# A change to a kernel

A Trainium2 kernel in raw Bass. Each change is traced through the code before it is run; then its result is given, and at the end why.

## The inputs

From the reference program:

~~~python
D_MODEL = 1024
BATCH = 1
SEQ = 512
DEPTH = 2
GRID_W = 64
CTX_LEN = 256
A_HEADS = 12
A_NOPE = 64
A_ROPE = 32
A_QK = A_NOPE + A_ROPE
A_V = 64
A_Q_RANK = 256
A_KV_RANK = 128
F_GROUPS = 4
F_CH = 64
F_WIDTH = F_GROUPS * F_CH
Q_END = A_Q_RANK
KV_END = Q_END + A_KV_RANK
R_END = KV_END + A_ROPE
A_IN = R_END + F_WIDTH
A_MIX = A_HEADS * A_V + F_WIDTH
C_HEADS = 16
C_DH = 64
C_WIDTH = C_HEADS * C_DH
WIN_R = 8
WIN_C = 16
D_FF = 2816
N_EXPERTS = 8
TOP_K = 2
D_FF_EXPERT = 1408
ROPE_THETA = 10000.0
EPS = 1e-6
Q_BLOCK = 128
kernel_name = "hybrid_mla_fourier_natten_moe_dit"
_drawn_inputs = setup_inputs
def setup_inputs(seed: int = 0) -> dict:
    key = jax.random.key(seed)
    ks = iter(jax.random.split(key, 32))
    ne, no = (DEPTH + 1) // 2, DEPTH // 2
    def nrm(shape, scale):
        return jax.random.normal(next(ks), shape, jnp.float32) * scale
    def gain(shape):
        return 1.0 + nrm(shape, 0.05)
    D = D_MODEL
    return {
        "x": nrm((BATCH, SEQ, D), 1.0),
        "c": nrm((BATCH, D), 1.0),
        "ctx": nrm((BATCH, CTX_LEN, D), 1.0),
        "c_ctx": nrm((D,), 1.0),
        "w_mod": nrm((DEPTH, D, 6 * D), D ** -0.5),
        "b_mod": nrm((DEPTH, 6 * D), 0.01),
        "norm_g": gain((DEPTH, 2, D)),
        "a_w_in": nrm((ne, D, A_IN), D ** -0.5),
        "a_g_cq": gain((ne, A_Q_RANK)),
        "a_g_ckv": gain((ne, A_KV_RANK)),
        "a_w_uq": nrm((ne, A_Q_RANK, A_HEADS * A_QK), A_Q_RANK ** -0.5),
        "a_w_ukv": nrm((ne, A_KV_RANK, A_HEADS * (A_NOPE + A_V)), A_KV_RANK ** -0.5),
        "a_g_q": gain((ne, A_QK)),
        "a_g_k": gain((ne, A_QK)),
        "a_w_out": nrm((ne, A_MIX, D), A_MIX ** -0.5),
        "f_w_gate": nrm((ne, D, D_FF), D ** -0.5),
        "f_w_up": nrm((ne, D, D_FF), D ** -0.5),
        "f_w_down": nrm((ne, D_FF, D), D_FF ** -0.5),
        "c_w_in": nrm((no, D, 3 * C_WIDTH), D ** -0.5),
        "c_g_q": gain((no, C_DH)),
        "c_g_k": gain((no, C_DH)),
        "c_rpb": nrm((no, C_HEADS, 2 * WIN_R - 1, 2 * WIN_C - 1), 0.2),
        "c_w_out": nrm((no, C_WIDTH, D), C_WIDTH ** -0.5),
        "m_w_router": nrm((no, D, N_EXPERTS), D ** -0.5),
        "m_w_gate": nrm((no, N_EXPERTS, D, D_FF_EXPERT), D ** -0.5),
        "m_w_up": nrm((no, N_EXPERTS, D, D_FF_EXPERT), D ** -0.5),
        "m_w_down": nrm((no, N_EXPERTS, D_FF_EXPERT, D), D_FF_EXPERT ** -0.5),
    }
def setup_inputs(seed=0):
    import zlib
    import numpy as np
    out = dict(_drawn_inputs(seed))
    spreads = {}
    factors = {'a_g_cq': 8.0,
     'a_g_ckv': 2.822,
     'a_g_q': 4.584,
     'a_g_k': 3.912,
     'c_g_q': 3.952,
     'c_g_k': 8.0,
     'c_rpb': 3.691}
    for name, (base, spread) in spreads.items():
        noise = np.random.default_rng([zlib.crc32(name.encode()), seed]).standard_normal(out[name].shape)
        drawn = base * np.exp(spread * noise) if base else spread * noise
        out[name] = __import__('jax').numpy.asarray(drawn.astype(out[name].dtype))
    for name, factor in factors.items():
        out[name] = (out[name] * factor).astype(out[name].dtype)
    return out
~~~

## The kernel

This version passes the check below. Parts that the changes do not touch are left out, as marked.

~~~python
from contextlib import ExitStack
import numpy as np
import concourse.bass as bass
from concourse import mybir
F32 = mybir.dt.float32
F32R = mybir.dt.float32r
I32 = mybir.dt.int32
ALU = mybir.AluOpType
ACT = mybir.ActivationFunctionType
AX = mybir.AxisListType.X
ds = bass.ds
P = 128
D = 1024
KC = D // P
SEQ, CTX = 512, 256
T = SEQ + CTX
GRID_W, ROWS = 64, 8
EPS = 1e-6
A_HEADS, A_NOPE, A_ROPE, A_QK = 12, 64, 32, 96
A_QR, A_KVR = 256, 128
PAIRS0, PAIRS1 = A_HEADS // 2, 8
DH = 64
# ... lines 23 to 27 left out
BLK = 256
# ... lines 29 to 42 left out
LO0, USED0 = 4, 1
# ... lines 44 to 47 left out
def plan():
    at, u, f = {}, [0, 0, 0], [0, 0, 0]
# ... lines 50 to 56 left out
        at[name] = At(list(u), list(f))
# ... lines 58 to 60 left out
AT = plan()
NORM_AT = {"n0": 0, "n1": 1, "n2": 4, "n3": 5}
# ... lines 63 to 66 left out
def _build(nc, io, ctx, stop_after):
    def sem(name):
        return ctx.enter_context(nc.semaphore(name))
    at = [(nc.sbuf_base + 63) // 64 * 64]
    def place(name, shape, dt, offset=None):
        size = int(np.prod(shape[1:])) * 4
        off = at[0] if offset is None else offset
        t = nc.alloc_sbuf_tensor_at(name, shape, dt, offset=off)
        if offset is None:
            at[0] += (size + 31) // 32 * 32
        return t
# ... lines 78 to 86 left out
    ones = place("ones", [P, P], F32)
# ... lines 88 to 92 left out
    eps = place("eps", [P, 3], F32)
# ... lines 94 to 102 left out
    res = place("res", [P, KC, T], F32)
# ... lines 104 to 111 left out
    def bank(b, a, n):
        return PS[:, b, a:a + n]
# ... lines 114 to 145 left out
    pt0_start = b0.at
    pt0 = [b0.pair(f"pt0_{i}", [P, T]) for i in range(2)]
    b0.at = pt0_start
# ... lines 149 to 151 left out
    b0.at = pt0_start + 4 * T * 4
# ... lines 153 to 163 left out
    pt1_start = b1.at
    pt1 = [b1.pair(f"pt1_{i}", [P, 5 * P]) for i in range(2)]
    b1.at = pt1_start
    qx1 = b1("qx1", [P, SEQ])
    rk1 = b1("rk1", [P, T])
    b1.at = pt1_start + 4 * 5 * P * 4
    sq1 = b1("sq1", [P, T])
    sqq1 = b1("sqq1", [P, SEQ])
    asm = Area(max(b0.at, b1.at))
# ... lines 173 to 182 left out
    f_ = Area(x_start)
    xg = f_.pair("xg", [P, KC, BLK])
    hx = [f_(f"hx{i}", [P, BLK]) for i in range(3)]
    sg = [f_(f"sg{i}", [P, BLK]) for i in range(3)]
    hb = [f_.pair(f"hb{i}", [P, BLK]) for i in range(3)]
    fn_sq = [f_(f"fn_sq{i}", [P, SEQ]) for i in range(2)]
    fn_rs = f_("fn_rs", [P, SEQ])
    fn_z = [f_(f"fn_z{i}", [P, SEQ]) for i in range(2)]
    fn_x = [f_(f"fn_x{i}", [P, BLK]) for i in range(2)]
# ... lines 192 to 197 stand in the diff
    tri = f_("tri", [P, P])
    iot = f_("iot", [P, BLK])
    ltj = f_("ltj", [P, 8, 8])
    itn = f_("itn", [P, COLS])
    lg = f_("lg", [P, 4, 8])
    r64 = f_("r64", [P, 4, 8, 8])
    r64b = f_("r64b", [P, 4, 8, 8])
    rank = f_("rank", [P, 4, 8])
    seltok = f_("seltok", [P, 4, 8])
# ... lines 207 to 222 left out
    gm = f_("gm", [P, 4, BLK], F32R)
    gt = f_("gt", [P, 2, SEQ], F32R)
    wslot = f_("wslot", [P, 2])
    yx = [f_(f"yx{i}", [P, D]) for i in range(2)]
    yhl = f_.pair("yhl", [P, 2, D])
    assert max(f_.at, asm.at, o0.at, ap_.at, a0t.at) <= nc.sbuf_usable_end, (
        f_.at, asm.at, o0.at, ap_.at, a0t.at, nc.sbuf_usable_end)
# ... lines 230 to 241 left out
    used = [sem(f"used{i}") for i in range(3)]
    nr = [sem(f"norm_{w}") for w in ("sq", "sum", "std", "rstd", "z", "x", "hi", "lo")]
# ... lines 244 to 251 left out
    a_sem[1]["sadd"], a_sem[1]["bias"] = sem("a1_sadd"), sem("a1_bias")
    s_zero = sem("s_zero")
    ff = {n: {w: sem(f"{n}_{w}") for w in ("hm", "sg", "hh", "h")} for n in ("mlp", "exp")}
    y_evac = sem("y_evac")
# ... lines 256 to 267 left out
    PHASES = {n: k for k, n in enumerate((
        "mods0", "norm0", "ain", "lat", "four", "att0", "split0", "out0", "mlp", "mods1", "norm1",
# ... lines 270 to 277 left out
    CONSTS = (("ident", ident), ("ones", ones), ("cond", cond), ("bmod", bmod), ("ng", ng), ("gcol", gcol),
              ("ones96", ones96), ("ones64", ones64), ("onesr", onesr), ("half2", half2), ("hl_sum", hl_sum), ("eps", eps), ("qtab", qtab),
              ("ktab", ktab), ("xT", res))
    E_CONSTS = (("wr", wr), ("tri", tri), ("iot", iot), ("ltj", ltj), ("itn", itn), ("erow", erow))
    @block.sync
    def _(sp):
# ... lines 284 to 302 left out
        def load_list(name, rows, slots):
            base = AT[name].u
            for n, row in enumerate(rows):
                if n >= slots:
                    for r in range(3):
                        sp.wait_ge(lo_ready[r], LO0 + base[r] + n - slots + 1)
# ... lines 309 to 319 left out
        def load_chunks(g0, row0, base):
            for c in range(EX_CHUNKS):
                sp.wait_ge(lo_ready[2], g0 + (base[2] + c + LO0 - (1 if c < 2 else 2)))
# ... lines 323 to 328 left out
        sp.wait_ge(s_phase, 4 * (PHASES["mlp"] + 1))
        load_mods(1)
        slots_split(AT["pr1"].u)
        base = AT["pr1"].u
        for n in range(PAIRS1):
            if n >= 2:
                for r in range(3):
                    sp.wait_ge(lo_ready[r], LO0 + base[r] + n - 1)
# ... lines 337 to 341 left out
            sp.dma_start(biasb[:, :, :], io["bias"][n]).then_inc(a_sem[1]["bias"], 16)
# ... lines 343 to 349 left out
        with sp.Fori(0, ITEMS) as it:
            live = sp.value_load(tabi[0:1, 0, ds(it, 1)], min_val=0, max_val=1)
            row = sp.value_load(tabi[0:1, 1, ds(it, 1)], min_val=0, max_val=TR_END - EX_CHUNKS)
# ... lines 353 to 355 left out
        sp.dma_start(io["out"], res[:, :, 0:SEQ]).then_inc(s_out, 16)
        sp.wait_ge(s_out, 16)
    def hi_unit(act, r, src, cols, s, n_full, n_used):
        act.wait_ge((raw_full + [m_full3])[s], n_full * 16)
        act.wait_ge(used[r], n_used + USED0)
        act.activation(whi[r][:, 0:cols], src, ACT.Copy).then_inc(hi_ready[r], 1)
    def lo_unit(dve, r, src, cols, n):
        dve.wait_ge(hi_ready[r], n)
        dve.tensor_tensor(wlo[r][:, 0:cols], src, whi[r][:, 0:cols].bitcast(F32), ALU.subtract
                          ).then_inc(lo_ready[r], 1)
    def norm_pe(pe, nb, n, sq):
        SQ, SUM = nr[:2]
        for k in range(KC):
            pe.wait_ge(SQ, nb * 8 + (k + 1))
            for a, b in pieces(n):
                ins = pe.matmul(slot(3, a, b), ones[:, :], sq[k % 2][:, a:b], start=k == 0, stop=k == KC - 1)
            ins.then_inc(SUM, 1)
    def norm_act(act, nb, src, n, sq, rs, z, xf, cols, dst_hi):
        SQ, SUM, STD, RSTD, Z, X, HI, LO = nr
        for k in range(KC):
            if k >= 2:
                act.wait_ge(SUM, nb * 8 + (k - 1))
            act.activation(sq[k % 2][:, 0:n], src(k), ACT.Square).then_inc(SQ, 1)
        act.wait_ge(SUM, nb * 8 + 8)
        act.activation(rs[:, 0:n], slot(3, 0, n), ACT.Sqrt, bias=eps[:, 0:1], scale=1.0 / D).then_inc(STD, 1)
        for k in range(KC):
            act.wait_ge(Z, nb * 8 + (k + 1))
            if dst_hi is None:
                if k >= 2:
                    act.wait_ge(e_sem["xt"], k - 1)
            elif k >= 2:
                act.wait_ge(LO, nb * 8 + (k - 1))
            parts = cols(k)
            for a, b, scale, shift in parts:
                ins = act.activation(xf[k % 2][:, a:b], z[k % 2][:, a:b], ACT.Identity, bias=shift, scale=scale)
            ins.then_inc(X, 1)
            if dst_hi is not None:
                act.wait_ge(X, nb * 8 + (k + 1))
                act.activation(dst_hi(k), xf[k % 2][:, 0:n], ACT.Copy).then_inc(HI, 1)
    def norm_dve(dve, nb, src, n, rs, z, xf, dst_hi, dst_lo):
        SQ, SUM, STD, RSTD, Z, X, HI, LO = nr
        dve.wait_ge(STD, nb + 1)
        dve.reciprocal(rs[:, 0:n], rs[:, 0:n]).then_inc(RSTD, 1)
        dve.wait_ge(RSTD, nb + 1)
        for k in range(KC + 1):
            if k < KC:
                if k >= 2:
                    dve.wait_ge(X, nb * 8 + (k - 1))
                dve.tensor_tensor(z[k % 2][:, 0:n], src(k), rs[:, 0:n], ALU.mult).then_inc(Z, 1)
            if k >= 1 and dst_lo is not None:
                dve.wait_ge(HI, nb * 8 + k)
                dve.tensor_tensor(dst_lo(k - 1), xf[(k - 1) % 2][:, 0:n], dst_hi(k - 1).bitcast(F32),
                                  ALU.subtract).then_inc(LO, 1)
    def res_all(k):
        return res[:, k, :]
    def res_lat(k):
        return res[:, k, 0:SEQ]
    def res_block(t):
        return lambda k: res[:, k, ds(t * BLK, BLK)]
    def cols_all(l):
        return lambda k: [(0, SEQ, nsc[:, l, 0, k, 0:1], mods[:, l, k, 0:1]),
                          (SEQ, T, nsc[:, l, 0, k, 1:2], mods[:, l, k, 1:2])]
    def cols_block(t):
# ... lines 419 to 425 stand in the diff
            pe.wait_ge(F["h"], g0 + (c + 1))
            if c == 0:
                y_wait()
            first, last = y_start and c == 0, y_stop and c == EX_CHUNKS - 1
            if ymode == "channels":
                h = [t[:, 0:N] for t in hb[c % 3]]
                for m in range(KC):
                    o = bank(m // 2, (m % 2) * BLK, N)
                    for n, (a, b) in enumerate(((0, 0), (0, 1), (1, 0))):
                        ins = pe.matmul(o, (whi, wlo)[a][2][:, m * P:(m + 1) * P], h[b],
                                        start=first and n == 0 and m % 2 == 0, stop=last and n == 2,
                                        skip_group_check=True)
            else:
                for j in range(N // P):
                    for q in range(2):
                        ins = mm3(pe, bank(2 * j + q, 0, 512), [t[:, j * P:(j + 1) * P] for t in hb[c % 3]],
                                  [t[2][:, q * 512:(q + 1) * 512] for t in (whi, wlo)], first, last)
            ins.then_inc(used[2], 1)
        for c in range(EX_CHUNKS):
            pe.wait_ge(F["hm"], g0 + (c + 1))
            for r in range(2):
# ... lines 447 to 460 stand in the diff
                    item * [4, 4, 3][c % 3] + (at_.f[c % 3] + c // 3 + 1), g0 + (at_.u[r] + c))
        hi(0, 0)
        hi(1, 0)
        then()
        for c in range(EX_CHUNKS):
            if c < EX_CHUNKS - 1:
                hi(0, c + 1)
            act.wait_ge(used[1], g0 + (at_.u[1] + c + 1 + USED0))
            act.activation(sg[c % 3][:, 0:N], bank(4 + c % 3, 0, N), ACT.Silu).then_inc(F["sg"], 1)
            if c < EX_CHUNKS - 1:
                hi(1, c + 1)
# ... lines 472 to 478 stand in the diff
        lo(0, 0)
        lo(1, 0)
        then()
        for c in range(EX_CHUNKS):
            if c < EX_CHUNKS - 1:
                lo(0, c + 1)
            dve.wait_ge(F["sg"], g0 + (c + 1))
            dve.tensor_tensor(hx[c % 3][:, 0:N], sg[c % 3][:, 0:N], bank(4 + c % 3, BLK, N), ALU.mult
                              ).then_inc(F["hm"], 1)
            if c < EX_CHUNKS - 1:
                lo(1, c + 1)
            dve.wait_ge(F["hh"], g0 + (c + 1))
# ... lines 491 to 496 stand in the diff
        n = UNITS[l][r]
        hi_unit(act, r, raw[s][:, r, 0:n], n, s, fills + 1, i + AT[("pr0", "pr1")[l]].u[r])
    def pair_lo(dve, l, i, s, fills, r):
        n = UNITS[l][r]
        lo_unit(dve, r, raw[s][:, r, 0:n], n, i + (AT[("pr0", "pr1")[l]].u[r] + 1))
    def steps_of(l):
        out = []
        for h in range(2):
            if l == 0:
# ... lines 506 to 552 left out
    def att_act(act, l, i, nxt):
# ... lines 554 to 558 left out
        def out(j):
            h, b = steps[j][:2]
            act.wait_ge(A["o"], i * J + (j + 1 + npt))
            act.activation(mix[h * 64:(h + 1) * 64, ds(i, 1), b * P:(b + 1) * P],
                           slot(j % 4, 768, 896)[h * 64:(h + 1) * 64, :], ACT.Copy).then_inc(A["oev"], 1)
        for j in range(J + 3):
            if j >= 3:
                out(j - 3)
            if j < J:
# ... lines 568 to 572 left out
                if l == 0:
                    a = 0 if b < 4 else 512
                    act.activation(p[j % 2][:, 0:n], slot(j % 4, a, a + n), ACT.Exp, bias=nneg[:, c:c + 1],
                                   scale=rq[:, h * 6 + b:h * 6 + b + 1], accum_out=rsum[:, c:c + 1]
                                   ).then_inc(A["exp"], 1)
                else:
                    act.activation(p[j % 2][:, 0:n], p[j % 2][:, 0:n], ACT.Exp, bias=nneg[:, c:c + 1],
# ... lines 580 to 588 left out
    def att_dve(dve, l, i, nxt):
# ... lines 590 to 594 left out
        def turned(j):
            n = len(steps[j][2]) * P
            dve.wait_ge(A["hi"], i * J + (j + 1))
            dve.tensor_tensor(pt[j % npt][1][:, 0:n], slot(j % 4, 0, n), pt[j % npt][0][:, 0:n].bitcast(F32),
                              ALU.subtract).then_inc(A["lo"], 1)
        for j in range(J + 2):
            if j < J:
# ... lines 602 to 605 left out
                if l == 0:
# ... lines 607 to 609 left out
                    dve.tensor_scalar(nneg[:, c:c + 1], nmax[:, c:c + 1], rq[:, h * 6 + b:h * 6 + b + 1], -1.0,
                                      ALU.mult, ALU.mult).then_inc(A["neg"], 1)
                else:
                    if j == 0:
                        dve.wait_ge(A["bias"], i * 16 + 16)
# ... lines 615 to 628 left out
            if j < J:
                dve.wait_ge(A["exp"], i * J + (j + 1))
                dve.reciprocal(rinv[:, c:c + 1], rsum[:, c:c + 1]).then_inc(A["inv"], 1)
            if J - 2 <= j <= J and nxt:
                pair_lo(dve, l, *nxt, ROLE_ORDER[j - J + 2])
    def att_pool(pool, l, i):
# ... lines 635 to 638 left out
        for j in range(J):
            n = len(steps[j][2]) * P
            pool.wait_ge(A["inv"], i * J + (j + 1))
            pool.tensor_tensor(p[j % 2][:, 0:n], p[j % 2][:, 0:n],
                               rinv[:, j % 8:j % 8 + 1].broadcast_to([P, n]), ALU.mult).then_inc(A["p"], 1)
# ... lines 644 to 663 left out
    def norm_act_first(act, nb):
        for k in range(KC):
            if k >= 2:
                act.wait_ge(nr[1], nb * 8 + (k - 1))
            act.activation(fn_sq[k % 2][:, :], res_lat(k), ACT.Square).then_inc(nr[0], 1)
        act.wait_ge(nr[1], nb * 8 + 8)
        act.activation(fn_rs[:, :], slot(3, 0, SEQ), ACT.Sqrt, bias=eps[:, 0:1], scale=1.0 / D).then_inc(nr[2], 1)
    def turned_hi(act, k):
        act.wait_ge(e_sem["xt"], k + 1)
        act.activation(xt[0][:, :, k * P:(k + 1) * P], bank(k % 4, 0, 512).rearrange("p (b c) -> p b c", b=4),
                       ACT.Copy).then_inc(e_sem["xthi"], 1)
# ... lines 675 to 679 left out
    def _(pe):
        for r in range(3):
            pe.sem_inc(used[r], USED0)
# ... lines 683 to 685 left out
        def mods_pe(l):
# ... lines 687 to 693 left out
            with pe.Fori(0, N_MOD // 4) as j:
                for b in range(3):
                    pe.wait_ge(m_row, j * 3 + (12 * l + b + 1))
                    for q in range(4):
# ... lines 698 to 704 left out
                        ins.then_inc(used[r], 1)
# ... lines 706 to 709 left out
        def linear(nm, subs, x, n, before):
            for m in range(subs):
                r, t = m % 3, m // 3
                pe.wait_ge(lin_evac, before + m + 1)
                pe.wait_ge(lo_ready[r], LO0 + AT[nm].u[r] + t + 1)
# ... lines 715 to 718 left out
                ins.then_inc(used[r], 1)
# ... lines 720 to 749 left out
        pe.drain().then_inc(used[0], 1)
        pe.wait_ge(falo, 6)
        for u in range(4):
# ... lines 753 to 760 left out
            ins.then_inc(used[r], 1)
# ... lines 762 to 769 left out
        ins.then_inc(used[2], 1)
        phase_end(pe, "four")
        def pair0(i, nxt):
# ... lines 773 to 778 left out
            ins.then_inc(used[1], 1)
# ... lines 780 to 793 left out
            queries(1).then_inc(used[0], 1)
# ... lines 795 to 804 left out
            ins.then_inc(used[2], 1)
# ... lines 806 to 812 left out
                    pe.wait_ge(A["kx"], i * 2 + 2)
                if j == 3:
                    pe.wait_ge(A["rqs"], i + 1)
                    pe.wait_ge(A["vlo"], i + 1)
                if j == 6:
                    pe.wait_ge(A["klo"], i * 2 + 2)
                    pe.wait_ge(A["qlo"], i * 2 + 2)
            att_pe(pe, 0, i, before)
        pairs(pe, 0, pair0)
        phase_end(pe, "att0")
# ... lines 823 to 834 stand in the diff
        norm_pe(pe, NORM_AT["n2"], T, sqb)
        phase_end(pe, "norm1")
        def pair1(i, nxt):
            A, u = a_sem[1], AT["pr1"].u
            def project(r, slot_, n, ks):
                for k in ks:
                    for a, b in pieces(n):
                        ins = mm3(pe, slot(slot_, a, b), [w[r][:, k * P:(k + 1) * P] for w in (whi, wlo)],
                                  [x[:, k, a:b] for x in xn], k == 0, k == KC - 1)
# ... lines 844 to 846 left out
            project(1, 1, T, range(KC)).then_inc(used[1], 1)
# ... lines 848 to 853 left out
            project(0, 2, SEQ, range(2, KC)).then_inc(used[0], 1)
            pe.wait_ge(lo_ready[2], i + (u[2] + LO0 + 1))
            project(2, 3, T, range(KC)).then_inc(used[2], 1)
# ... lines 857 to 882 left out
        norm_pe(pe, NORM_AT["n3"], SEQ, fn_sq)
        pe.wait_ge(E["in"], 16 * len(E_CONSTS))
        for k in range(KC):
            pe.wait_ge(nr[5], (NORM_AT["n3"]) * 8 + k + 1)
            if k >= 4:
                pe.wait_ge(E["xtlo"], k - 3)
            for b in range(4):
                ins = pe.transpose(bank(k % 4, b * P, P), xfm[k % 2][:, b * P:(b + 1) * P], ident[:, :])
            for b in range(4):
                ins = pe.matmul(bank(5, b * 8, 8), xfm[k % 2][:, b * P:(b + 1) * P], wr[:, k, :],
# ... lines 893 to 895 left out
        for b in range(4):
            for b2 in range(b + 1):
                ins = pe.matmul(bank(4, b * 8, 8), (tri if b2 == b else ones)[:, :], seltok[:, b2, :],
                                start=b2 == 0, stop=b2 == b)
        for b2 in range(4):
            ins = pe.matmul(bank(4, 32, 8), ones[:, :], seltok[:, b2, :], start=b2 == 0, stop=b2 == 3)
        ins.then_inc(E["pos"], 1)
        phase_end(pe, "router")
        def gather(g):
            pe.wait_ge(E["gm"], g + 1)
            for k in range(KC):
                pe.wait_ge(E["xlo"], g * 8 + (k + 1))
                for b in range(4):
                    for w in range(2):
                        ins = pe.matmul(bank(5 + k % 3, 0, BLK), xt[w][:, b, k * P:(k + 1) * P], gm[:, b, :],
                                        start=b == 0 and w == 0, stop=b == 3 and w == 1)
                ins.then_inc(E["gmt"], 1)
        def item(it, N):
            J = N // P
            pe.wait_ge(E["xlo"], it * 8 + 11)
            for j in range(J):
                for b in range(4):
                    ins = pe.matmul(bank(5, j, 1), gm[:, b, j * P:(j + 1) * P].bitcast(F32),
# ... lines 919 to 941 left out
    def _(act):
# ... lines 943 to 947 left out
        act.activation(scond_hl[:, :, 0:2], scond[:, :, :], ACT.Copy).then_inc(s_scond, 1)
        def mods_act(l):
            name = ("md0", "md1")[l]
            u, f = AT[name].u, AT[name].f + [4 * l]
            with act.Fori(0, N_MOD // 4) as j:
                for b in range(3):
# ... lines 954 to 959 left out
                    act.activation(mrow[b][:, :], bank(b, 0, 512), ACT.Copy).then_inc(m_row, 1)
        mods_act(0)
        phase_end(act, "mods0")
        norm_act(act, 0, res_all, T, sqb, rstd, zb, xfb, cols_all(0), lambda k: xn[0][:, k, :])
        phase_end(act, "norm0")
        def linear_hi(nm, m):
            r, t = m % 3, m // 3
            hi_unit(act, r, raw[t][:, r, :], U, t, AT[nm].f[t] + 1, AT[nm].u[r] + t)
        for m in range(3):
            linear_hi("ain", m)
        for m in range(6):
            if m + 3 < 6:
                linear_hi("ain", m + 3)
            act.wait_ge(used[m % 3], USED0 + AT["ain"].u[m % 3] + m // 3 + 1)
            act.activation(plat[:, m, :], slot(m % 4, 0, T), ACT.Copy).then_inc(lin_evac, 1)
        phase_end(act, "ain")
        SQ, SUM, STD, X, HI, LO, KR = c_sem
        for kc in range(2):
            act.activation(l0_sq[:, kc, :], plat[:, kc, :], ACT.Square).then_inc(SQ, 1)
        act.activation(l0_x[:, 0, :], plat[:, 2, :], ACT.Square).then_inc(SQ, 1)
        act.activation(sqr[:, :], plat[:, 3, :], ACT.Square)
        act.wait_ge(SUM, 1)
        act.activation(l0_rs[:, 0, :], slot(0, 0, T), ACT.Sqrt, bias=eps[:, 0:1], scale=1.0 / A_QR).then_inc(STD, 1)
        act.wait_ge(SUM, 2)
        act.activation(l0_rs[:, 1, :], slot(1, 0, T), ACT.Sqrt, bias=eps[:, 0:1], scale=1.0 / A_KVR).then_inc(STD, 1)
        for n, (dst, src) in enumerate(((cq[0][:, 0, :], l0_t[:, 0, :]), (cq[0][:, 1, :], l0_t[:, 1, :]),
                                        (ckv[0][:, :], l0_x[:, 1, :]))):
            act.wait_ge(X, n + 1)
            act.activation(dst, src, ACT.Copy).then_inc(HI, 1)
        phase_end(act, "lat")
        fa, fahi, falo, fev, fhi, flo = f_sem
        for ch in range(2):
            act.activation(ff_hl[0][:, ch, :], plat[:, 4 + ch, :], ACT.Copy).then_inc(fhi, 1)
        for m in range(3):
            linear_hi("four", m)
        for tb in range(6):
            act.wait_ge(fa, tb + 1)
            act.activation(four_a[0][:, tb, :], slot(tb % 4, 0, 512), ACT.Copy).then_inc(fahi, 1)
        for m in range(3, 6):
            linear_hi("four", m)
        act.wait_ge(used[2], USED0 + AT["four"].u[2] + 2)
        for ch in range(2):
            act.activation(mix0[:, 6 + ch, :], slot(ch, 0, T), ACT.Copy)
        phase_end(act, "four")
        def pair0(i, nxt):
            A, u = a_sem[0], AT["pr0"].u
            act.wait_ge(used[1], i + (u[1] + USED0 + 1))
            act.activation(sqk0[:, :], slot(2, 0, T), ACT.Square).then_inc(A["ksq"], 1)
            act.wait_ge(A["qm"], i + 1)
            act.activation(sqq0[:, 0, :], slot(0, 0, T), ACT.Square).then_inc(A["qsq"], 1)
            act.wait_ge(A["qx"], i * 2 + 1)
            act.activation(q0[0][:, 0, :], qx0[0][:, :], ACT.Copy).then_inc(A["qhi"], 1)
            act.wait_ge(A["ks"], i + 1)
            act.activation(rk0[:, :], slot(3, 0, T), ACT.Sqrt, bias=eps[:, 0:1], scale=1.0 / A_QK
                           ).then_inc(A["kstd"], 1)
            act.wait_ge(used[0], i + (u[0] + USED0 + 1))
            act.activation(sqq0[:, 1, :], slot(1, 0, T), ACT.Square).then_inc(A["qsq"], 1)
            act.wait_ge(used[2], i + (u[2] + USED0 + 1))
            act.activation(rqs[:, 0:12], slot(3, 1000, 1012), ACT.Sqrt, bias=eps[:, 1:2]).then_inc(A["rqs"], 1)
            act.activation(v0[0][:, :, :], slot(3, 0, T), ACT.Copy).then_inc(A["vhi"], 1)
            for h in range(2):
# ... lines 1021 to 1023 left out
                act.activation(k0[0][:, h, :], kx0[h][:, :], ACT.Copy).then_inc(A["khi"], 1)
            act.wait_ge(A["qx"], i * 2 + 2)
            act.activation(q0[0][:, 1, :], qx0[1][:, :], ACT.Copy).then_inc(A["qhi"], 1)
            att_act(act, 0, i, nxt)
        for r in ROLE_ORDER:
            pair_hi(act, 0, 0, 0, AT["pr0"].f[0], r)
        pairs(act, 0, pair0)
        phase_end(act, "att0")
        for k in range(KC):
            act.activation(mix0_hl[0][:, k, :], mix0[:, k, :], ACT.Copy).then_inc(mx_hi, 1)
        phase_end(act, "split0")
# ... lines 1035 to 1046 stand in the diff
        norm_act(act, NORM_AT["n2"], res_all, T, sqb, rstd, zb, xfb, cols_all(1), lambda k: xn[0][:, k, :])
        phase_end(act, "norm1")
        def pair1(i, nxt):
            A, u = a_sem[1], AT["pr1"].u
            act.wait_ge(used[1], i + (u[1] + USED0 + 1))
            act.activation(sq1[:, :], slot(1, 0, T), ACT.Square).then_inc(A["ksq"], 1)
            act.wait_ge(A["ks"], i + 1)
            act.activation(rk1[:, :], slot(0, 0, T), ACT.Sqrt, bias=eps[:, 0:1], scale=1.0 / DH
                           ).then_inc(A["kstd"], 1)
            act.wait_ge(used[0], i + (u[0] + USED0 + 1))
            act.activation(sqq1[:, :], slot(2, 0, SEQ), ACT.Square).then_inc(A["qsq"], 1)
            act.wait_ge(A["kx"], i + 1)
            act.activation(k1[0][:, :], rk1[:, :], ACT.Copy).then_inc(A["khi"], 1)
            act.wait_ge(A["qx"], i + 1)
            for h in range(2):
                rows = slice(h * 64, h * 64 + 64)
                ins = act.activation(q1[0][rows, h, :], qx1[rows, :], ACT.Copy)
            ins.then_inc(A["qhi"], 1)
            act.wait_ge(used[2], i + (u[2] + USED0 + 1))
            act.activation(sq1[:, :], slot(3, 0, T), ACT.Copy).then_inc(A["vc"], 1)
            act.wait_ge(A["rq"], i + 1)
            act.activation(rqs[:, 0:8], slot(2, 1000, 1008), ACT.Sqrt, bias=eps[:, 2:3]).then_inc(A["rqs"], 1)
            act.wait_ge(A["vt"], i + 1)
            act.activation(v1[0][:, :, :], slot(3, 0, T), ACT.Copy).then_inc(A["vhi"], 1)
# ... lines 1071 to 1075 left out
        for k in range(KC):
            act.activation(mix1_hl[0][:, k, :], mix1[:, k, :], ACT.Copy).then_inc(mx_hi, 1)
# ... lines 1078 to 1082 left out
        n3 = NORM_AT["n3"]
        norm_act_first(act, n3)
        for k in range(KC):
            act.wait_ge(nr[4], n3 * 8 + k + 1)
            if k >= 2:
                act.wait_ge(E["xt"], k - 1)
            a, b, scale, shift = cols_moe(k)[0]
            act.activation(xfm[k % 2][:, :], fn_z[k % 2][:, :], ACT.Identity, bias=shift, scale=scale
                           ).then_inc(nr[5], 1)
# ... lines 1092 to 1097 left out
        def gathered_hi(g, ks):
            for k in ks:
                act.wait_ge(E["gmt"], g * 8 + (k + 1))
                act.activation(xg[0][:, k, :], bank(5 + k % 3, 0, BLK), ACT.Copy).then_inc(E["xhi"], 1)
        def item(it, N):
            J = N // P
            def turned_selection():
                act.wait_ge(E["sc"], it + 1)
                for j in range(J):
                    ins = act.activation(gt[:, j, :], bank(7 - j, 0, 512), ACT.Copy)
                ins.then_inc(E["gt"], 1)
            ffn_act(act, "exp", it * EX_CHUNKS, it, AT["exp"], N, turned_selection)
            act.wait_ge(used[2], it * EX_CHUNKS + (AT["exp"].u[2] + USED0 + EX_CHUNKS))
            for part in range(2):
                yb, j, a, b = y_part(J, part)
                act.activation(yx[part][:, a:b], yb, ACT.Copy, scale=wslot[:, j:j + 1]).then_inc(E["yx"], 1)
                act.wait_ge(E["yx"], it * 2 + (part + 1))
                act.activation(yhl[0][:, j, a:b], yx[part][:, a:b], ACT.Copy).then_inc(E["yhi"], 1)
                gathered_hi(it + 1, range(2) if part == 0 else range(2, KC))
        gathered_hi(0, range(KC))
        items(act, item)
        phase_end(act, "moe")
    @block.vector
    def _(dve):
# ... lines 1122 to 1124 left out
        for n in ("mlp", "exp"):
            dve.sem_inc(ff[n]["hm"], 2)
        dve.sem_inc(y_evac, 1)
# ... lines 1128 to 1172 left out
        link(dve.tensor_scalar(csg[:, :], qtab[:, :], gcol[:, 3:4], None, ALU.mult))
        dve.wait_ge(STD, 1)
        link(dve.reciprocal(l0_rs[:, 0, :], l0_rs[:, 0, :]))
        dve.wait_ge(STD, 2)
        link(dve.reciprocal(l0_rs[:, 1, :], l0_rs[:, 1, :]))
# ... lines 1178 to 1180 left out
        for src, g, rs, dst, hi, lo in vals:
            dve.scalar_tensor_tensor(out=dst, in0=src, scalar=gcol[:, g:g + 1], in1=rs, op0=ALU.mult,
                                     op1=ALU.mult).then_inc(X, 1)
        for n, (src, g, rs, dst, hi, lo) in enumerate(vals):
            dve.wait_ge(HI, n + 1)
            dve.tensor_tensor(lo, dst, hi.bitcast(F32), ALU.subtract).then_inc(LO, 1)
        phase_end(dve, "lat")
        fa, fahi, falo, fev, fhi, flo = f_sem
        for ch in range(2):
            dve.wait_ge(fhi, ch + 1)
            dve.tensor_tensor(ff_hl[1][:, ch, :], plat[:, 4 + ch, :], ff_hl[0][:, ch, :].bitcast(F32),
                              ALU.subtract).then_inc(flo, 1)
        for m in range(3):
            linear_lo("four", m)
        for tb in range(6):
            dve.wait_ge(fahi, tb + 1)
            dve.tensor_tensor(four_a[1][:, tb, :], slot(tb % 4, 0, 512), four_a[0][:, tb, :].bitcast(F32),
                              ALU.subtract).then_inc(falo, 1)
# ... lines 1199 to 1201 left out
        def pair0(i, nxt):
            A, u = a_sem[0], AT["pr0"].u
            def queries(h):
                dve.wait_ge(A["qsq"], i * 2 + (h + 1))
                dve.tensor_tensor(qx0[h][:, :], slot(h, 0, T), csg[:, :], ALU.mult).then_inc(A["qx"], 1)
# ... lines 1207 to 1209 left out
            dve.reciprocal(rk0[:, :], rk0[:, :]).then_inc(A["rk"], 1)
            dve.wait_ge(A["rk"], i + 1)
            for h in range(2):
# ... lines 1213 to 1215 left out
                dve.scalar_tensor_tensor(out=kx0[h][0:64, :], in0=slot(2, 0, T)[rows, :], scalar=gcol[rows, 4:5],
                                         in1=rk0[rows, :], op0=ALU.mult, op1=ALU.mult).then_inc(A["kx"], 1)
                if h == 0:
                    dve.tensor_tensor(kx0[0][64:128, :], krope[0:64, :], rk0[0:64, :], ALU.mult).then_inc(A["kd"], 1)
            queries(1)
            for h in range(2):
                dve.wait_ge(A["khi"], i * 2 + (h + 1))
                dve.tensor_tensor(k0[1][:, h, :], kx0[h][:, :], k0[0][:, h, :].bitcast(F32), ALU.subtract
                                  ).then_inc(A["klo"], 1)
            dve.wait_ge(A["rqs"], i + 1)
            dve.reciprocal(rq[:, 0:12], rqs[:, 0:12]).then_inc(A["rqd"], 1)
            dve.wait_ge(A["vhi"], i + 1)
            dve.tensor_tensor(v0[1][:, :, :], slot(3, 0, T), v0[0][:, :, :].bitcast(F32), ALU.subtract
# ... lines 1229 to 1235 left out
        for k in range(KC):
            dve.wait_ge(mx_hi, k + 1)
            dve.tensor_tensor(mix0_hl[1][:, k, :], mix0[:, k, :], mix0_hl[0][:, k, :].bitcast(F32), ALU.subtract)
        phase_end(dve, "split0")
        def out_dve(nm, l, parts):
            for m in range(3):
                linear_lo(nm, m)
            for m in range(8):
                dve.wait_ge(used[m % 3], USED0 + AT[nm].u[m % 3] + m // 3 + 1)
                for n, (a, b, s) in enumerate(parts):
                    ins = dve.scalar_tensor_tensor(out=res[:, m, a:b], in0=slot(m % 4, a, b),
                                                   scalar=mods[:, l, 2 * KC + m, s:s + 1], in1=res[:, m, a:b],
                                                   op0=ALU.mult, op1=ALU.add)
                ins.then_inc(lin_evac, 1)
                if m + 3 < 8:
                    linear_lo(nm, m + 3)
        out_dve("out0", 0, [(0, SEQ, 0), (SEQ, T, 1)])
        for dst, src in ((nscr, nsc[:, 0, 1, :, :]), (nshr, mods[:, 0, 3 * KC:4 * KC, :]),
                         (ngtr, mods[:, 0, 5 * KC:6 * KC, :])):
# ... lines 1255 to 1271 stand in the diff
        norm_dve(dve, NORM_AT["n2"], res_all, T, rstd, zb, xfb, lambda k: xn[0][:, k, :], lambda k: xn[1][:, k, :])
        phase_end(dve, "norm1")
        for t in q1:
            dve.tensor_copy(t[64:128, 0, :].rearrange("p (a b) -> p a b", b=64),
                            ones64[64:128, 0:64].unsqueeze(1).broadcast_to([64, 8, 64]))
            ins = dve.tensor_copy(t[0:64, 1, :].rearrange("p (a b) -> p a b", b=64),
                                  ones64[0:64, 64:128].unsqueeze(1).broadcast_to([64, 8, 64]))
        ins.then_inc(s_zero, 1)
        dve.wait_ge(s_zero, 1)
        def pair1(i, nxt):
# ... lines 1282 to 1284 left out
            dve.reciprocal(rk1[:, :], rk1[:, :]).then_inc(A["rk"], 1)
            dve.wait_ge(A["rk"], i + 1)
            dve.scalar_tensor_tensor(out=rk1[:, :], in0=slot(1, 0, T), scalar=gcol[:, 7:8], in1=rk1[:, :],
                                     op0=ALU.mult, op1=ALU.mult).then_inc(A["kx"], 1)
            dve.wait_ge(A["qsq"], i + 1)
            dve.tensor_scalar(qx1[:, :], slot(2, 0, SEQ), gcol[:, 6:7], None, ALU.mult).then_inc(A["qx"], 1)
            dve.wait_ge(A["khi"], i + 1)
            dve.tensor_tensor(k1[1][:, :], rk1[:, :], k1[0][:, :].bitcast(F32), ALU.subtract).then_inc(A["klo"], 1)
            dve.wait_ge(A["qhi"], i + 1)
            for h in range(2):
                rows = slice(h * 64, h * 64 + 64)
                ins = dve.tensor_tensor(q1[1][rows, h, :], qx1[rows, :], q1[0][rows, h, :].bitcast(F32), ALU.subtract)
            ins.then_inc(A["qlo"], 1)
            dve.wait_ge(A["rqs"], i + 1)
            dve.reciprocal(rq[:, 0:8], rqs[:, 0:8]).then_inc(A["rqd"], 1)
            dve.wait_ge(A["vhi"], i + 1)
            dve.tensor_tensor(v1[1][:, :, :], slot(3, 0, T), v1[0][:, :, :].bitcast(F32), ALU.subtract
# ... lines 1302 to 1308 left out
        for k in range(KC):
            dve.wait_ge(mx_hi, KC + k + 1)
            dve.tensor_tensor(mix1_hl[1][:, k, :], mix1[:, k, :], mix1_hl[0][:, k, :].bitcast(F32), ALU.subtract)
# ... lines 1312 to 1315 left out
        n3 = NORM_AT["n3"]
        dve.wait_ge(nr[2], n3 + 1)
        link(dve.reciprocal(fn_rs[:, :], fn_rs[:, :]))
        def turned_lo(k):
            dve.wait_ge(E["xthi"], k + 1)
            dve.tensor_tensor(xt[1][:, :, k * P:(k + 1) * P], bank(k % 4, 0, 512).rearrange("p (b c) -> p b c", b=4),
                              xt[0][:, :, k * P:(k + 1) * P].bitcast(F32), ALU.subtract).then_inc(E["xtlo"], 1)
        for k in range(KC):
            if k >= 2:
                dve.wait_ge(nr[5], n3 * 8 + k - 1)
            dve.tensor_tensor(fn_z[k % 2][:, :], res_lat(k), fn_rs[:, :], ALU.mult).then_inc(nr[4], 1)
# ... lines 1327 to 1332 left out
        link(dve.tensor_copy(lg[:, :, :], bank(5, 0, 32).rearrange("p (b e) -> p b e", b=4)))
        for b in range(4):
# ... lines 1335 to 1338 left out
            link(dve.tensor_tensor(r64b[:, b, :, :], r64b[:, b, :, :], ltj[:, :, :], ALU.mult))
        link(dve.tensor_tensor(r64[:, :, :, :], r64[:, :, :, :], r64b[:, :, :, :], ALU.add))
# ... lines 1341 to 1343 left out
        dve.tensor_tensor(wexp[:, :, :], lg[:, :, :], lmax[:, :].unsqueeze(2).broadcast_to([P, 4, 8]),
                          ALU.subtract).then_inc(E["exps"], 1)
        dve.wait_ge(E["exps"], 2)
        dve.wait_ge(E["sel"], 1)
        link(dve.tensor_tensor(wexp[:, :, :], wexp[:, :, :], seltok[:, :, :], ALU.mult))
        link(dve.reduce_sum(wsum[:, :], wexp[:, :, :], AX))
        link(dve.reciprocal(wsum[:, :], wsum[:, :]))
        link(dve.tensor_tensor(comb[:, :, :], wexp[:, :, :], wsum[:, :].unsqueeze(2).broadcast_to([P, 4, 8]), ALU.mult))
        dve.wait_ge(E["pos"], 1)
        link(dve.tensor_scalar(posn[:, :, :], bank(4, 0, 32).rearrange("p (b e) -> p b e", b=4), 1.0, None, ALU.add))
        link(dve.tensor_tensor(posn[:, :, :], posn[:, :, :], seltok[:, :, :], ALU.mult))
# ... lines 1355 to 1393 left out
        def gathered_lo(g, ks):
            for k in ks:
                dve.wait_ge(E["xhi"], g * 8 + (k + 1))
                dve.tensor_tensor(xg[1][:, k, :], bank(5 + k % 3, 0, BLK), xg[0][:, k, :].bitcast(F32),
                                  ALU.subtract).then_inc(E["xlo"], 1)
        def item(it, N):
            J = N // P
            def next_selection():
                dve.wait_ge(E["ws"], it + 1)
                dve.tensor_copy(wslot[:, 0:J], bank(5, 0, J)).then_inc(E["wsc"], 1)
# ... lines 1404 to 1412 left out
            for m in range(KC):
                dve.wait_ge(E["sct"], it * 8 + (m + 1))
                dve.scalar_tensor_tensor(out=res[:, m, 0:SEQ], in0=bank(m % 4, 0, 512),
                                         scalar=mods[:, 1, 5 * KC + m, 0:1], in1=res[:, m, 0:SEQ],
                                         op0=ALU.mult, op1=ALU.add).then_inc(E["scev"], 1)
# ... lines 1418 to 1422 left out
    def _(pool):
        for name in ("mods0", "norm0", "ain", "lat", "four"):
            phase_end(pool, name)
        def pair0(i, nxt):
# ... lines 1427 to 1433 left out
            pool.tensor_tensor(kx0[1][:, :], krope[:, :], rk0[:, :], ALU.mult).then_inc(A["kr"], 1)
# ... lines 1435 to 1447 left out
def layout(x, c, ctx, c_ctx, w_mod, b_mod, norm_g, a_w_in, a_g_cq, a_g_ckv, a_w_uq, a_w_ukv, a_g_q, a_g_k,
# ... lines 1449 to 1490 left out
    a["eps"] = np.tile(np.array([EPS, A_QK * EPS, DH * EPS], f), (P, 1))
# ... lines 1492 to 1565 left out
    bias = np.concatenate(tiles, axis=2)
# ... lines 1567 to 1587 left out
~~~

## The check

Each version is built for the chip and then run in the instruction-level simulator with its race detector on. The run must end, and the outputs must be finite and agree with the reference within bounds. A version can fail by a data race, a semaphore race, a deadlock, NaN or inf, wrong values, a read of memory that it has not written, or a refusal by the build. The simulator fills memory that was never written with NaN and refuses most reads of bytes that still belong to an earlier tile.

## Change 1, to the kernel above

~~~diff
--- before.py
+++ after.py
@@ -192,6 +192,7 @@
     nscr = f_("nscr", [P, KC, 3])
     nshr = f_("nshr", [P, KC, 3])
     ngtr = f_("ngtr", [P, KC, 3])
+    xs = place("xs", [P, KC, BLK], F32, f_.at)
     xt = f_.pair("xt", [P, 4, D])
     xfm = [f_(f"xfm{i}", [P, SEQ]) for i in range(2)]
     wr = f_("wr", [P, KC, 8])
@@ -419,7 +420,7 @@
         return lambda k: [(0, BLK, nscr[:, k, ds(t, 1)], nshr[:, k, ds(t, 1)])]
     def cols_moe(k):
         return [(0, SEQ, nsc[:, 1, 1, k, 0:1], mods[:, 1, 3 * KC + k, 0:1])]
-    def ffn_pe(pe, nm, g0, base, N, ymode, y_start, y_stop, y_wait):
+    def ffn_pe(pe, nm, g0, base, N, ymode, y_start, y_stop, y_wait, x_wait=lambda k: None, between=lambda c: None):
         F = ff[nm]
         def down(c):
             pe.wait_ge(lo_ready[2], g0 + (base[2] + c + LO0 + 1))
@@ -447,14 +448,17 @@
                 pe.wait_ge(lo_ready[r], g0 + (base[r] + c + LO0 + 1))
                 n = BLK if c == 0 else N
                 for k in range(KC):
+                    if c == 0 and r == 0:
+                        x_wait(k)
                     ins = mm3(pe, bank(4 + c % 3, r * BLK, n),
                               [t[r][:, k * P:(k + 1) * P] for t in (whi, wlo)],
                               [t[:, k, 0:n] for t in xg], k == 0, k == KC - 1)
                 ins.then_inc(used[r], 1)
+            between(c)
             if c:
                 down(c - 1)
         down(EX_CHUNKS - 1)
-    def ffn_act(act, nm, g0, item, at_, N, then=lambda: None):
+    def ffn_act(act, nm, g0, item, at_, N, then=lambda: None, between=lambda c: None):
         F = ff[nm]
         def hi(r, c):
             hi_unit(act, r, raw[c % 3][:, r, :], U, c % 3,
@@ -472,7 +476,8 @@
             act.wait_ge(F["hm"], g0 + (c + 3))
             act.activation(hb[c % 3][0][:, 0:N], hx[c % 3][:, 0:N], ACT.Copy).then_inc(F["hh"], 1)
             hi(2, c)
-    def ffn_dve(dve, nm, g0, at_, N, then=lambda: None):
+            between(c)
+    def ffn_dve(dve, nm, g0, at_, N, then=lambda: None, between=lambda c: None):
         F = ff[nm]
         def lo(r, c):
             lo_unit(dve, r, raw[c % 3][:, r, :], U, g0 + (at_.u[r] + c + 1))
@@ -491,6 +496,38 @@
             dve.tensor_tensor(hb[c % 3][1][:, 0:N], hx[c % 3][:, 0:N], hb[c % 3][0][:, 0:N].bitcast(F32),
                               ALU.subtract).then_inc(F["h"], 1)
             lo(2, c)
+            between(c)
+    def next_norm_pe(pe, nb, g):
+        if g < KC:
+            pe.wait_ge(nr[0], nb * 8 + (g + 1))
+            pe.matmul(bank(7, 0, BLK), ones[:, :], fn_sq[g % 2][:, 0:BLK], start=g == 0, stop=g == KC - 1
+                      ).then_inc(nr[1], 1)
+    def next_norm_act(act, nb, t, g):
+        k = g - 10
+        if g < KC:
+            if g >= 2:
+                act.wait_ge(nr[1], nb * 8 + (g - 1))
+            act.activation(fn_sq[g % 2][:, 0:BLK], res_block(t)(g), ACT.Square).then_inc(nr[0], 1)
+        elif g == 8:
+            act.wait_ge(nr[1], nb * 8 + 8)
+            act.activation(fn_rs[:, 0:BLK], bank(7, 0, BLK), ACT.Sqrt, bias=eps[:, 0:1], scale=1.0 / D
+                           ).then_inc(nr[2], 1)
+        elif 0 <= k < KC:
+            act.wait_ge(nr[4], nb * 8 + (k + 1))
+            a, b, scale, shift = cols_block(t)(k)[0]
+            act.activation(xs[:, k, :], fn_z[k % 2][:, 0:BLK], ACT.Identity, bias=shift, scale=scale
+                           ).then_inc(nr[5], 1)
+    def next_norm_dve(dve, nb, t, g):
+        k = g - 10
+        if g == 9:
+            dve.wait_ge(nr[2], nb + 1)
+            dve.reciprocal(fn_rs[:, 0:BLK], fn_rs[:, 0:BLK]).then_inc(nr[3], 1)
+        elif 0 <= k < KC:
+            if k == 0:
+                dve.wait_ge(nr[3], nb + 1)
+            if k >= 2:
+                dve.wait_ge(nr[5], nb * 8 + (k - 1))
+            dve.tensor_tensor(fn_z[k % 2][:, 0:BLK], res_block(t)(k), fn_rs[:, 0:BLK], ALU.mult).then_inc(nr[4], 1)
     UNITS = [[512, 128, 128], [U, U, U]]
     ROLE_ORDER = (1, 0, 2)
     def pair_hi(act, l, i, s, fills, r):
@@ -823,12 +860,19 @@
         phase_end(pe, "split0")
         linear("out0", 8, mix0_hl, T, 6)
         phase_end(pe, "out0")
-        with pe.Fori(0, 3) as t:
-            norm_pe(pe, t + NORM_AT["n1"], BLK, fn_sq)
-            pe.wait_ge(nr[7], t * 8 + (NORM_AT["n1"] + 1) * 8)
+        n1 = NORM_AT["n1"]
+        def block_pe(t, more):
+            def between(c0):
+                return lambda c: next_norm_pe(pe, t + (n1 + 1), c0 + c) if more else None
             ffn_pe(pe, "mlp", t * 22, AT["mlp"].u, BLK, "channels", True, False,
-                   lambda: pe.wait_ge(y_evac, t + 1))
-            ffn_pe(pe, "mlp", t * 22 + 11, AT["mlp"].u, BLK, "channels", False, True, lambda: None)
+                   lambda: pe.wait_ge(y_evac, t + 1),
+                   lambda k: pe.wait_ge(nr[7], t * 8 + (n1 * 8 + k + 1)), between(0))
+            ffn_pe(pe, "mlp", t * 22 + 11, AT["mlp"].u, BLK, "channels", False, True, lambda: None,
+                   between=between(11))
+        norm_pe(pe, n1, BLK, fn_sq)
+        with pe.Fori(0, 2) as t:
+            block_pe(t, True)
+        block_pe(2, False)
         phase_end(pe, "mlp")
         mods_pe(1)
         phase_end(pe, "mods1")
@@ -1035,12 +1079,20 @@
         for m in range(8):
             linear_hi("out0", m)
         phase_end(act, "out0")
-        with act.Fori(0, 3) as t:
-            act.wait_ge(used[1], t * 22 + (AT["mlp"].u[1] + USED0))
-            norm_act(act, t + NORM_AT["n1"], res_block(t), BLK, fn_sq, fn_rs, fn_z, fn_x, cols_block(t),
-                     lambda k: xg[0][:, k, :])
-            ffn_act(act, "mlp", t * 22, t * 2, AT["mlp"], BLK)
-            ffn_act(act, "mlp", t * 22 + 11, t * 2 + 1, AT["mlp"], BLK)
+        n1 = NORM_AT["n1"]
+        norm_act(act, n1, lambda k: res[:, k, 0:BLK], BLK, fn_sq, fn_rs, fn_z, fn_x,
+                 lambda k: [(0, BLK, nscr[:, k, 0:1], nshr[:, k, 0:1])], lambda k: xg[0][:, k, :])
+        def block_act(t, more):
+            def between(c0):
+                return lambda c: next_norm_act(act, t + (n1 + 1), t + 1, c0 + c) if more else None
+            ffn_act(act, "mlp", t * 22, t * 2, AT["mlp"], BLK, between=between(0))
+            ffn_act(act, "mlp", t * 22 + 11, t * 2 + 1, AT["mlp"], BLK, between=between(11))
+        with act.Fori(0, 2) as t:
+            block_act(t, True)
+            act.wait_ge(used[1], t * 22 + (AT["mlp"].u[1] + USED0 + 22))
+            for k in range(KC):
+                act.activation(xg[0][:, k, :], xs[:, k, :], ACT.Copy).then_inc(nr[6], 1)
+        block_act(2, False)
         phase_end(act, "mlp")
         mods_act(1)
         phase_end(act, "mods1")
@@ -1255,17 +1307,30 @@
             for t, s in enumerate((0, 0, 1)):
                 dve.tensor_copy(dst[:, :, t], src[:, :, s])
         phase_end(dve, "out0")
-        with dve.Fori(0, 3) as t:
-            norm_dve(dve, t + NORM_AT["n1"], res_block(t), BLK, fn_rs, fn_z, fn_x,
-                     lambda k: xg[0][:, k, :], lambda k: xg[1][:, k, :])
-            ffn_dve(dve, "mlp", t * 22, AT["mlp"], BLK)
-            ffn_dve(dve, "mlp", t * 22 + 11, AT["mlp"], BLK)
-            dve.wait_ge(used[2], t * 22 + (AT["mlp"].u[2] + USED0 + 22))
-            for m in range(KC):
-                ins = dve.scalar_tensor_tensor(out=res[:, m, ds(t * BLK, BLK)], in0=bank(m // 2, (m % 2) * BLK, BLK),
-                                               scalar=ngtr[:, m, ds(t, 1)], in1=res[:, m, ds(t * BLK, BLK)],
-                                               op0=ALU.mult, op1=ALU.add)
-            ins.then_inc(y_evac, 1)
+        n1 = NORM_AT["n1"]
+        norm_dve(dve, n1, lambda k: res[:, k, 0:BLK], BLK, fn_rs, fn_z, fn_x,
+                 lambda k: xg[0][:, k, :], lambda k: xg[1][:, k, :])
+        def block_dve(t, more):
+            def between(c0):
+                return lambda c: next_norm_dve(dve, t + (n1 + 1), t + 1, c0 + c) if more else None
+            def output():
+                dve.wait_ge(used[2], t * 22 + (AT["mlp"].u[2] + USED0 + 22))
+                for m in range(KC):
+                    ins = dve.scalar_tensor_tensor(
+                        out=res[:, m, ds(t * BLK, BLK)], in0=bank(m // 2, (m % 2) * BLK, BLK),
+                        scalar=ngtr[:, m, ds(t, 1)], in1=res[:, m, ds(t * BLK, BLK)], op0=ALU.mult, op1=ALU.add)
+                ins.then_inc(y_evac, 1)
+            ffn_dve(dve, "mlp", t * 22, AT["mlp"], BLK, between=between(0))
+            ffn_dve(dve, "mlp", t * 22 + 11, AT["mlp"], BLK, between=between(11))
+            if more:
+                for k in range(KC):
+                    dve.wait_ge(nr[6], t * 8 + ((n1 + 1) * 8 + k + 1))
+                    dve.tensor_tensor(xg[1][:, k, :], xs[:, k, :], xg[0][:, k, :].bitcast(F32), ALU.subtract
+                                      ).then_inc(nr[7], 1)
+            output()
+        with dve.Fori(0, 2) as t:
+            block_dve(t, True)
+        block_dve(2, False)
         phase_end(dve, "mlp")
         mods_dve(1)
         phase_end(dve, "mods1")
~~~

### Trace

1. The hunks, in order.
 - Hunk 1 adds `xs` ([P, 8, 256] F32, 8 KiB per partition) at `f_.at`, the offset where the `xt` pair starts.
 - Hunks 2 and 3 give `ffn_pe` an `x_wait(k)` before the gate matmuls of chunk 0, and a `between(c)` after the gate and up matmuls of chunk c, before `down(c - 1)`.
 - Hunks 3 to 5 give `ffn_act` and `ffn_dve` a `between(c)` at the end of each chunk, after `hi(2, c)` and `lo(2, c)`, and add `next_norm_pe/act/dve` on `fn_sq`, `fn_rs`, `fn_z`, `xs`, bank 7 and `nr[0..5]`.
 - Hunk 6 (PE) takes norm n1 out of the loop, runs blocks 0 and 1 in `Fori(0, 2)` with `more=True`, and block 2 after it.
 - Hunk 7 (ACT) does the same, and adds eight copies `xs` to `xg[0]` that increment `nr[6]`.
 - Hunk 8 (DVE) does the same, and adds the low half of `xg` with `nr[7]` before the residual update.

2. Does `xs` destroy live data? It covers the first 8 KiB of `xt[0]`, which takes 4*1024*4 = 16 KiB. `xt` is written by `turned_hi` in the router phase, after the `mlp` phase and layer 1's attention. The printed writers of `xs` are the `next_norm_act` calls in the mlp. `wr` and the later constants are placed after the whole `xt` pair. It adds no space, because `xt` follows at the same offset. The alias closes on the printed phases.

3. Do PSUM banks collide? In the mlp, `down` writes `bank(m // 2, ...)`, banks 0 to 3, and gate/up use `bank(4 + c % 3, ...)`, banks 4 to 6. `next_norm_pe` accumulates in `bank(7, 0, BLK)`. The Trainium skill's PSUM page says that a first matmul clears the written-bits of its whole bank on the quadrants it writes; bank 7 holds no other group here. The ACT read of bank 7 at g=8 waits for all eight sums. This closes.

4. Do the norm counters keep pace? n1 is nb=1 and the new norms are nb = t + 2, so 2 and 3; n2 is 4. Per new norm there are eight `nr[0]` from g=0..7, eight `nr[1]`, one `nr[2]` at g=8, one `nr[3]` at g=9, eight `nr[4]` and eight `nr[5]` at g=10..17, eight `nr[6]` and eight `nr[7]`. g reaches 21 and 18..21 do nothing. Totals agree with `NORM_AT`.

5. Is the first norm still ordered with the gate matmuls? `x_wait` is `pe.wait_ge(nr[7], t * 8 + (n1 * 8 + k + 1))`. At t=0 this needs 9 for k=0 and 16 for k=7. `norm_dve` supplies eight increments above the eight of n0. Each low half waits on its high half, so both copies of column k are ready. The second role needs no repeat, as PE has already passed k=7. This closes.

6. Now `between` at t=0, with nb=2, chunk by chunk. The PE order in the loop is: gate/up of c, then `between(c)`, then `if c: down(c - 1)`.
 ACT in chunk c does `hi(0, c+1)`, the Silu, `hi(1, c+1)`, the `hb` copy, `hi(2, c)`, and only then `between(c)`, which issues the Square for g=c.
 Chunk 0: `hi(2, 0)` needs `used[2]` at `u[2] + 0 + USED0`, which is the state on entry. ACT passes it and issues Square 0, and `nr[0]` goes from 16 to 17. PE in `between(0)` needs 2*8 + 1 = 17 and passes. There is no `down(-1)`.

7. Chunk 1. PE finishes gate and up of chunk 1, which release `used[0]` and `used[1]`. It then enters `between(1)` with `pe.wait_ge(nr[0], nb * 8 + (g + 1))`, that is 18. The only source of the eighteenth increment is ACT's Square for g=1, at the end of ACT's chunk 1.
 ACT must first get through `hi(2, 1)`. Its call passes `g0 + (at_.u[r] + c)` and `hi_unit` does `act.wait_ge(used[r], n_used + USED0)`, so it needs `used[2] >= u[2] + 1 + USED0`.

8. Question: can `used[2]` already stand there? Its base is fixed by printed lines. PE starts it with `pe.sem_inc(used[r], USED0)`, USED0 is 1, and DVE's `output` waits for `u[2] + USED0 + 22` as the mark for 22 completed `down` calls of a block. So on entry the value is `u[2] + USED0`, and each `down` adds one through `ins.then_inc(used[2], 1)`. The value needed for `hi(2, 1)` therefore comes from `down(0)`. The plan's body is left out, but this relation does not depend on its numbers.

9. Where is `down(0)`? On PE it follows `between(1)`: the diff prints `between(c)` and then `if c: down(c - 1)`. PE cannot issue it before its wait for 18 passes. The Trainium skill's overview gives each engine its own instruction stream with its own program counter; its TensorE page allows only LDWEIGHTS to be pulled ahead, with matmuls starting and completing in program order. Nothing moves `down(0)` past the wait.
 The cycle is: PE `between(1)` waits on Square 1; Square 1 follows `hi(2, 1)` on ACT; `hi(2, 1)` waits on `down(0)`; `down(0)` follows `between(1)` on PE.

10. Could another engine break it? DVE increments neither `nr[0]` nor `used[2]`. In chunk 1 it can do `hm`, `h` and then stops at `lo(2, 1)`, which needs `hi_ready[2]` from the blocked `hi(2, 1)`. Could ACT reach Square 1 by another path? `next_norm_act` is called only from the trailing `between(c)`. The single `whi[2]` buffer makes the `used[2]` wait a real one, present for both halves of a block. The suspicion stands, on every schedule.

11. The remaining places, briefly. At the loop's end ACT waits for `u[1] + USED0 + 22` before overwriting `xg[0]`, so the last gate/up reads are done; DVE's write of `xg[1]` follows `nr[6]`, behind that same wait. `output` reads `res` of block t while the early norm reads block t+1, which is disjoint. The reuse of `fn_sq` waits on `nr[1]`, and of `fn_z` on `nr[5]`. ACT copies from SBUF, and DVE subtracts from SBUF, so the operands are legal. No earlier fault appears.

12. Weighing: the addressing, counters and banks of the overlapped norm hold. The placing of `between(c)` ahead of `down(c - 1)` on PE closes a wait cycle with `hi(2, c)` at block 0, chunk 1, before any output of the mlp. It is certain and no other fault is met before it. The forecast is that the kernel hangs there.

Verdict before the run: it deadlocks (chance of passing: 3 in 100).

### Result

The version deadlocked.

~~~text
DeadlockException: Deadlock detected!
simulate(): machine quiescent with 11 timeline(s) still parked — deadlock:
  Core 0: ACT waits for PE, PE waits for ACT.
  The program has branches, so an instruction said to be still to come may never run.
  Core 0: ACT is stuck at I-12183 (Activation, kernel.py:362): used2 (Sem120) is 29 and must be >= 30. PE I-3684 (Matmult, kernel.py:436) would add 1, but comes 27 instructions after I-3653, where PE is stuck; 75 more instructions would add to it.
  Core 0: PE is stuck at I-3653 (Matmult, kernel.py:503): norm_sq (Sem121) is 17 and must be >= 18. ACT I-12160 (Activation, kernel.py:510) adds 1 on each pass of its loop, and ACT is stuck in that loop at I-12183; 23 more instructions would add to it.
  Core 0: DVE is stuck at I-15317 (TensorTensor, kernel.py:365): hi_ready2 (Sem114) is 29 and must be >= 30. ACT I-12151 (Activation, kernel.py:362) adds 1 on each pass of its loop, and ACT is stuck in that loop at I-12183; 75 more instructions would add to it.
  Core 0: SP is stuck at I-380 (EventSemaphore, just before kernel.py:294): lo_ready2 (Sem117) is 33 and must be >= 34. DVE I-15303 (TensorTensor, kernel.py:365) adds 1 on each pass of its loop, and DVE is stuck in that loop at I-15317; 75 more instructions would add to it.
  Core 0: PL is stuck a
~~~

## Trying a fix

Step 9 found this cycle. ACT's `hi(2, 1)` has used2 at 29 and needs 30; PE's `between(1)` has norm_sq at 17 and needs 18. A repair must let `down(c - 1)` precede `between(c)` on PE.

~~~diff
--- before.py
+++ after.py
@@ -455,7 +455,7 @@
                               [t[:, k, 0:n] for t in xg], k == 0, k == KC - 1)
                 ins.then_inc(used[r], 1)
-            between(c)
             if c:
                 down(c - 1)
+            between(c)
         down(EX_CHUNKS - 1)
     def ffn_act(act, nm, g0, item, at_, N, then=lambda: None, between=lambda c: None):
~~~

`down(c - 1)` needs the results of chunk c - 1, which no engine holds back for the square of chunk c. ACT can then pass `hi(2, c)` and issue that square. Counts, banks and addresses stay unchanged. The remaining risk is a hidden fault later in the overlap: the reuse of `fn_z` and `xs`, or ACT reading its own `xs` after the `used[1]` wait. Both appear ordered through other engines, so passing is likely. Chance of passing: 87 in 100.

The patched version passed the check.

The run confirms the reordered `ffn_pe` on the simulator; no chip ran it. It cures the fault: `down(c - 1)` no longer stands behind a wait on work that needs it, and no wait is dropped. The try's "must" is too strong: issuing ACT's Square of chunk c ahead of `hi(2, c)` would also open this cycle, though no run tried it.

## Why change 1 failed

The deciding rule comes from the code and the skill pages: each engine runs its own stream with its own program counter, and PE's matmuls start in program order, so no `down(0)` can pass PE's wait.

Before the change, each block's norm ended before `ffn_pe` began, so PE met no wait on a Square between a chunk's matmuls and `down(c - 1)`.

A chip would hang too; the Trainium skill's page on hangs names unsatisfiable semaphore waits as a usual cause.

The trace in hindsight. The trace's forecast was right, and steps 7 to 9 decided it. The message's counts make `u[2]` 28, a value the trace rightly did without; it also shows DVE stopped at `lo(2, 1)`, as step 10 said.

Step 2 rests partly on left-out lines, the body of `pair`. The failing run stopped at chunk 1, so it did not test the later places in step 11. The patched version, which keeps the `xs` alias and bank 7, ran through them and the check found no fault there.

To carry over. When work is interleaved into a pipelined loop on several engines, list for each new wait what its producer must first get past on its own engine, and check that nothing those steps need, directly or through a third engine, is issued later than the wait on the waiting engine.
